# A change to a kernel

A Trainium2 kernel in raw Bass. Each change is traced through the code before it is run; then its result is given, and at the end why.

## The inputs

From the reference program:

~~~python
D_MODEL = 1024
BATCH = 1
SEQ = 512
DEPTH = 2
D_MIX = D_MODEL
N_DIRS = 2
DN_HEADS = 4
DN_DK = 128
DN_DV = 128
DN_KEY = DN_HEADS * DN_DK
DN_VAL = DN_HEADS * DN_DV
DN_CONV = 5
DN_CHUNK = 64
HY_WIDTH = D_MIX - DN_VAL
HY_ORDER = 2
HY_SHORT = 3
HY_EMB = 33
HY_FILTER_HIDDEN = 64
HY_DIRS = 2
HY_FAST_DECAY_PCT = 0.3
HY_SLOW_DECAY_PCT = 1.5
HY_DECAY_TARGET = 1e-2
D_FF = 2816
RMS_EPS = 1e-6
_O_Q = DN_KEY
_O_K = 2 * DN_KEY
_O_V = _O_K + DN_VAL
_O_Z = _O_V + DN_VAL
_O_B = _O_Z + N_DIRS * DN_HEADS
_O_A = _O_B + N_DIRS * DN_HEADS
D_IN = _O_A + 3 * HY_WIDTH
IN_SPLITS = (_O_Q, _O_K, _O_V, _O_Z, _O_B, _O_A)
N_MIXERS = 2
N_ATTN_LAYERS = (DEPTH + 1) // 2
N_POOL_LAYERS = DEPTH // 2
GRID_W = 64
EPS = 1e-6
HEAD_DIM = 64
N_HEADS = D_MODEL // HEAD_DIM
N_KV_HEADS = 4
GQA_GROUP = N_HEADS // N_KV_HEADS
Q_BLOCK = 128
ROPE_THETA = 10000.0
ROPE_PAIRS = HEAD_DIM // 4
QKV_DIM = (N_HEADS + 2 * N_KV_HEADS) * HEAD_DIM
POOL_WINDOWS = (2, 4, 8, 16)
MEM_LEN = 256
def setup_inputs(seed=0):
    out = dict(first_inputs(seed))
    for name, value in second_inputs(seed + 1).items():
        if name != "x":
            out[name + "_2"] = value
    return out
def setup_inputs(seed=0):
    import zlib
    import numpy as np
    out = dict(_drawn_inputs(seed))
    spreads = {}
    factors = {'ffn1_norm': 2.858,
     'dn_norm': 4.247,
     'hy_f_freq': 7.313,
     'hy_norm': 2.939,
     'ffn2_norm': 4.752,
     'attn_norm_2': 5.619,
     'attn_q_gain_2': 8.0,
     'attn_k_gain_2': 8.0,
     'xattn_norm_2': 7.494,
     'mem_norm_2': 5.213,
     'ffn_conv_b_2': 8.218,
     'pool_norm_2': 2.741,
     'pool_scale_2': 2.694,
     'ffn_norm_2': 3.156}
    for name, (base, spread) in spreads.items():
        noise = np.random.default_rng([zlib.crc32(name.encode()), seed]).standard_normal(out[name].shape)
        drawn = base * np.exp(spread * noise) if base else spread * noise
        out[name] = __import__('jax').numpy.asarray(drawn.astype(out[name].dtype))
    for name, factor in factors.items():
        out[name] = (out[name] * factor).astype(out[name].dtype)
    return out
~~~

## The kernel

This version passes the check below. Parts that the changes do not touch are left out, as marked.

~~~python
import math
from contextlib import ExitStack, contextmanager
import numpy as np
import concourse.bass as bass
from concourse import mybir
F32 = mybir.dt.float32
F32R = mybir.dt.float32r
ACT = mybir.ActivationFunctionType
ALU = mybir.AluOpType
AXIS = mybir.AxisListType
P = 128
T = 512
D = 1024
DEPTH = 2
KD = D // P
TT = T // P
D_FF = 2816
NF = D_FF // P
HEADS = 4
DIRS = 2
DN_CONV = 5
HY = 512
HYT = HY // P
ORDERS = 2
HY_CONV = 3
EMB = 33
HID = 64
EPS = 1e-6
A_HEADS, A_KV, A_DIM = 16, 4, 64
MEM = 256
MT = MEM // P
X_HEADS, X_DIM = 4, 256
POOL_WINDOWS = (2, 4, 8, 16)
C_FFN1, C_MIX, C_FFN2 = 0, 8, 16
C_DNCONV = 24
C_HYCONV = C_DNCONV + 12 * DN_CONV
C_HYBIAS = C_HYCONV + 12 * HY_CONV
# ... lines 38 to 41 left out
N_COLS = C_DTB + 8
C2_MIX, C2_X, C2_MEM, C2_FFN, C2_SCALE = 0, 8, 16, 24, 32
# ... lines 44 to 48 left out
class Stage:
    ended = []
    def __init__(self, nc, name, settle=False):
        self.nc, self.name, self.settle = nc, name, settle
        self.made = {}
        self.ctx, self.sems = ExitStack(), ExitStack()
        self.block = nc.Block(no_gpsimd_drain=True)
# ... lines 56 to 59 left out
    def sem(self, what):
        if what not in self.made:
            self.made[what] = self.sems.enter_context(self.nc.semaphore(f"{self.name}_{what}"))
        return self.made[what]
    def sb(self, name, shape, dtype=F32):
        return self.ctx.enter_context(self.nc.sbuf_tensor(f"{self.name}_{name}", shape, dtype))
# ... lines 66 to 81 left out
    def free():
# ... lines 83 to 85 left out
class Renamed:
    def __init__(self, stage, prefix):
        self.stage, self.prefix = stage, prefix
    def sem(self, what):
        return self.stage.sem(self.prefix + what)
class Steps:
    def __init__(self, eng, sem):
        self.eng, self.sem, self.count, self.base = eng, sem, 0, 0
    def then_wait(self, ins):
        ins.then_inc(self.sem, 1)
        self.count += 1
        self.eng.wait_ge(self.sem, self.base + self.count)
    @contextmanager
    def loop(self, i, turns, per_turn):
        before, self.base, self.count = self.base + self.count, self.base + self.count + i * per_turn, 0
        yield
        assert self.count == per_turn, self.count
        self.base, self.count = before + turns * per_turn, 0
def over_heads(ap, n):
    return ap.unsqueeze(2).broadcast_to([P, ap.shape[1], n])
def for_heads(ap, heads=HEADS):
    return ap.unsqueeze(1).broadcast_to([P, heads, ap.shape[1]])
# ... lines 108 to 113 left out
UNIT = 2 * KD * P
AHEAD = 4
# ... lines 116 to 118 left out
class Early:
    def __init__(self, nc, ctx, m, name, src, first, slots=(0, 1), kind=None, ahead=AHEAD):
        self.nc, self.m, self.src, self.first, self.slots, self.kind = nc, m, src, first, slots, kind
        self.ahead = ahead
        self.loaded = [ctx.enter_context(nc.semaphore(f"{name}_early{slot}")) for slot in range(2)]
        self.more = [ctx.enter_context(nc.semaphore(f"{name}_more{slot}")) for slot in range(2)] \
            if kind == "heads" else None
    def load(self, sp, S, turns=None):
        for slot in self.slots:
# ... lines 128 to 131 left out
        for slot in range(2):
            sp.wait_ge(S.sem("next_split"), slot + 1)
            sp.dma_start(self.m.w_raw[:, slot, :], self.src[self.first + 2 + slot]).then_inc(self.more[slot], 16)
    def split_act(self, act, S, used=None, slot=0):
# ... lines 136 to 139 left out
            .then_inc(S.sem("next_hi"), 1)
    def split_dve(self, dve, S, slot=0):
        dve.wait_ge(S.sem("next_hi"), slot + 1)
# ... lines 143 to 145 left out
    def second_act(self, act, S, used=None):
        if self.kind in ("pairs", "rows"):
            self.split_act(act, S, used, 1)
    def second_dve(self, dve, S):
        if self.kind in ("pairs", "rows"):
            self.split_dve(dve, S, 1)
    def products(self, pe, S, mean=None):
# ... lines 153 to 162 left out
                pe.wait_ge(S.sem("squares"), 1)
# ... lines 164 to 173 left out
            pe.wait_ge(S.sem("squares"), 1)
# ... lines 175 to 181 left out
            pe.wait_ge(S.sem("squares"), 1)
            token_squares_pe(nc, m, m.ssq, 0)
    def out_products(self, pe, S, slot, j, tiles=range(KD // 2, KD), start=True):
# ... lines 185 to 192 left out
        self.raw, self.hi, self.lo, self.early = m.w_raw, m.w_hi, m.w_lo, early
        for slot in range(2):
# ... lines 195 to 197 left out
    def loads(self, sp, S, src, first, turns, base, width=UNIT):
# ... lines 199 to 216 left out
    def split_act(self, act, nc, S, slot, turn, width=UNIT):
# ... lines 218 to 220 left out
    def split_dve(self, dve, nc, S, slot, turn, width=UNIT):
# ... lines 222 to 227 left out
def square_dve(nc, m, steps, d, done=None):
    steps.then_wait(nc.vector.tensor_tensor(m.sq[:, :], m.x[:, d, :], m.x[:, d, :], ALU.mult))
    last = nc.vector.tensor_tensor(m.ssq[:, :], m.ssq[:, :], m.sq[:, :], ALU.add)
    if done is None:
        steps.then_wait(last)
    else:
        last.then_inc(done, 1)
def mean_square(nc, m):
    return nc.tensor.matmul(m.bank[7][:, :], m.mean[:, :], m.ssq[:, :], start=True, stop=True)
def root_act(act, nc, m, S):
    nc.scalar.activation(m.root[:, :], m.bank[7][:, :], ACT.Sqrt, bias=m.eps[:, 0:1]).then_inc(S.sem("rms"), 1)
def inverse_dve(dve, nc, m, S, steps, clear=True):
    dve.wait_ge(S.sem("rms"), 1)
    refine_rsqrt(nc, steps, m.rb[:, :], m.root[:, :], m.bank[7][:, :], m.sq[:, :])
    if clear:
        steps.then_wait(nc.vector.memset(m.ssq[:, :], 0.0))
def refine_rsqrt(nc, steps, y, root, square, tmp, eps=EPS):
    steps.then_wait(nc.vector.reciprocal(y, root))
    steps.then_wait(nc.vector.tensor_tensor(tmp, y, y, ALU.mult))
    steps.then_wait(nc.vector.scalar_tensor_tensor(tmp, square, eps, tmp, op0=ALU.add, op1=ALU.mult))
    steps.then_wait(nc.vector.tensor_scalar(tmp, tmp, -0.5, 1.5, ALU.mult, ALU.add))
    steps.then_wait(nc.vector.tensor_tensor(y, y, tmp, ALU.mult))
def hidden_act(act, nc, m, S, d, gain):
    act.wait_ge(S.sem("x_new"), d + 1)
    nc.scalar.activation(m.h_hi[:, d, :], m.x[:, d, :], ACT.Copy, scale=gain(d)).then_inc(S.sem("next_h_hi"), 1)
def hidden_dve(dve, nc, m, S, d, gain):
    dve.wait_ge(S.sem("next_h_hi"), d + 1)
    nc.vector.scalar_tensor_tensor(m.h_lo[:, d, :], m.x[:, d, :], gain(d), m.h_hi[:, d, :].bitcast(F32),
                                   op0=ALU.mult, op1=ALU.subtract).then_inc(S.sem("next_h"), 1)
def residual_dve(dve, nc, m, S, steps, d, psum, scale, gain, free=None):
    xd = m.x[:, d, :]
    nc.vector.scalar_tensor_tensor(xd, psum, scale, xd, op0=ALU.mult, op1=ALU.add).then_inc(S.sem("x_new"), 1)
    dve.wait_ge(S.sem("x_new"), d + 1)
    if free is not None:
        dve.sem_inc(free, 1)
    if d < KD - 1:
        square_dve(nc, m, steps, d)
    if gain is not None:
# ... lines 266 to 272 stand in the diff
            pe.wait_ge(S.sem(f"{free}{slot}"), i + base + 1)
        begun = first == "out" or (first == "heads" and slot == 0)
        left = range(KD // 2) if first == "out" else range(HEADS_AHEAD, KD) if begun else range(KD)
        for j, k in [(j, k) for k in range(ring.early.ahead, KD) for j in range(2)] if first == "pairs" and slot == 0 else \
                [(j, k) for j in range(2) for k in left]:
            w_hi, w_lo = ring.tile(slot, j * KD + k)
            last = product3(nc, m.bank[bank + 2 * slot + j][:, :], w_hi, w_lo, *x_tiles(k),
# ... lines 280 to 285 stand in the diff
    for slot in range(2):
        dve.sem_inc(S.sem(f"{free}{slot}"), 1)
def out_stage(nc, m, early, name, w, first, gain, then, renorm=None):
    turns = KD // 4
    with Stage(nc, name) as S:
        ring = Ring(S, m, early)
        @S.block.sync
        def _(sp):
            if early.more is None:
                ring.loads(sp, S, w, first + 2, turns - 1, 1)
            then.load(sp, S, turns)
        @S.block.tensor
        def _(pe):
            if renorm is not None:
                mean_square(nc, m).then_inc(S.sem("mean_square"), 1)
            for i in range(turns):
                pair_pe(pe, nc, m, S, ring, i, 0, lambda k: (m.o_hi[:, k, :], m.o_lo[:, k, :]), bank=OUT_BANK,
                        first=early.kind if i == 0 else None)
            then.products(pe, S)
# ... lines 305 to 308 left out
                act.wait_ge(S.sem("mean_square"), 1)
# ... lines 310 to 323 left out
        def _(dve):
            steps = Steps(dve, S.sem("dve_steps"))
# ... lines 326 to 329 left out
            for i in range(turns):
                for slot in range(2):
                    for j in range(2):
# ... lines 333 to 337 left out
                        residual_dve(dve, nc, m, S, steps, d, m.bank[OUT_BANK + 2 * slot + j][:, :], 1.0, gain,
                                     S.sem(f"pair_free{slot}") if j else None)
                    if i + 1 < turns:
                        ring.split_dve(dve, nc, S, slot, i + 1)
                    elif slot == 0:
# ... lines 343 to 349 stand in the diff
    begun = PLAIN // 2
    th, kh, quarter = T // 2, KD // 2, KD // 2 * P
    first, later = slice(0, th), slice(th, T)
    P1, M5, U2, U3 = range(4)
    with Stage(nc, name) as S:
        ring = Ring(S, m, early)
# ... lines 356 to 364 left out
        def over(what, shape, offset, dtype=F32R, base=at):
# ... lines 366 to 371 left out
        for s, base in enumerate((at, beside_at)):
# ... lines 373 to 385 left out
        def _(sp):
            ring.loads(sp, S, w_pair, pair_first + 2, begun - 1, 1)
            with sp.Fori(0, turns - begun) as i:
                for s in range(2):
                    row = w_pair[pair_first + PLAIN + 2 * i + s]
                    sp.wait_ge(S.sem(f"w_split{s}"), i + begun)
                    sp.dma_start(m.w_raw[:, s, :], row).then_inc(S.sem(f"w_loaded{s}"), 16)
            ring.loads(sp, S, w_down, down_first, KD, turns, half_width)
            if then is not None:
                then.load(sp, S, turns + KD)
        @S.block.tensor
        def _(pe):
            h_tile = lambda k: (m.h_hi[:, k, :], m.h_lo[:, k, :])
# ... lines 399 to 408 left out
            def seven(s, k):
# ... lines 410 to 423 left out
                product(c, r3_hi[s], r3_lo[s], summed(3), start=False).then_inc(done, 1)
# ... lines 425 to 431 stand in the diff
            with pe.Fori(0, turns - begun) as i:
                for s in range(2):
                    seven(s, i)
            def down(d, b, i, split=False):
                pe.wait_ge(S.sem(f"down_free{b}"), i + 1)
# ... lines 437 to 451 left out
            for s in range(2):
                pe.wait_ge(S.sem(f"banks_free{s}"), turns + 1)
            then.products(pe, S)
# ... lines 455 to 460 stand in the diff
                nc.scalar.activation(gate[:, :], gate[:, :], ACT.Silu).then_inc(S.sem(f"gate_silu{s}"), 1)
            def split_next(slot, i, width):
# ... lines 463 to 555 left out
            then.second_act(act, S, (S.sem("w_used1"), turns + KD))
        @S.block.vector
        def _(dve):
            steps = Steps(dve, S.sem("dve_steps"))
            ring.begin_dve(dve, nc, S)
# ... lines 561 to 566 stand in the diff
                nc.vector.tensor_tensor(gate[:, :], m.bank[2 * slot][:, :], m.rb[:, :], ALU.mult)\
                    .then_inc(S.sem(f"gate_scaled{slot}"), 1)
# ... lines 569 to 724 left out
            for d in range(KD):
# ... lines 726 to 744 left out
                if d < KD - 1:
# ... lines 746 to 752 stand in the diff
    begun = CONV_PLAIN // 2
    th, kh, quarter = T // 2, KD // 2, KD // 2 * P
    first, later = slice(0, th), slice(th, T)
    P1, M5, U2, U3 = range(4)
    with Stage(nc, name) as S:
        ring = Ring(S, m, early)
# ... lines 759 to 767 left out
        def over(what, shape, offset, dtype=F32R, base=at):
# ... lines 769 to 780 left out
        gate, up = gate_s[:, 0, :], gate_s[:, 1, :]
# ... lines 782 to 787 stand in the diff
                m.band = nc.alloc_sbuf_tensor_at("band", [P, len(POOL_WINDOWS), TT, BAND], F32,
                                                 offset=m.arena_end - BAND_SIZE)
                sp.dma_start(m.band[:, :, :, :], band_src).then_inc(m.band_loaded, 16)
            ring.loads(sp, S, w_pair, pair_first + 2, begun - 1, 1)
            with sp.Fori(0, sevens) as r:
# ... lines 793 to 796 left out
                sp.dma_start(m.w_raw[:, 1, :], w_pair[pair_first + 2 * begun + 1 + 2 * r]).then_inc(S.sem("w_loaded1"), 16)
                sp.wait_ge(S.sem("w_used0"), r + begun)
                sp.dma_start(r3_raw[:, :], row[:, t3]).then_inc(S.sem("r3_loaded"), 16)
            ring.loads(sp, S, w_pair, pair_first + 2 * (turns - 1), 1, turns - 1)
# ... lines 801 to 806 stand in the diff
            def quarter_of(k0, tokens):
# ... lines 808 to 817 left out
                done, copied = S.sem("products"), S.sem("copied")
# ... lines 819 to 834 left out
            pair_pe(pe, nc, m, S, ring, 0, 0, h_tile, first="pairs", free="banks_free")
            for i in range(1, begun):
                pair_pe(pe, nc, m, S, ring, i, 0, h_tile, free="banks_free")
# ... lines 838 to 840 left out
                pair_pe(pe, nc, m, S, ring, r, begun, h_tile, free="banks_free", slots=(1,))
            pair_pe(pe, nc, m, S, ring, turns - 1, 0, h_tile, free="banks_free")
# ... lines 843 to 859 left out
            for slot in range(2):
                pe.wait_ge(S.sem(f"banks_free{slot}"), turns + 1)
# ... lines 862 to 869 stand in the diff
                row = w_pair[pair_first + 2 * begun + 2 * r].rearrange("p (a b q) -> p a b q", a=2, b=2)
                pool.wait_ge(S.sem("w_loaded0"), 16 * (r + begun))
                pool.dma_start(m.w_raw[:, 0, back].rearrange("p (a q) -> p a q", a=2), row[:, :, 0, :],
                               accum_op=ALU.add).then_inc(added, 16)
            pool.wait_ge(added, added_until + 16 * sevens)
        @S.block.scalar
        def _(act):
# ... lines 877 to 890 left out
                act.wait_ge(S.sem("products"), n)
# ... lines 892 to 980 left out
            for d in range(KD):
                for slot in range(2):
# ... lines 983 to 987 left out
                    elif slot == 0 and then is not None:
# ... lines 989 to 996 stand in the diff
            ring.begin_dve(dve, nc, S)
            free_banks(dve, S, "banks_free")
            for b in range(2):
                dve.sem_inc(S.sem(f"down_free{b}"), 1)
# ... lines 1001 to 1024 left out
                dve.wait_ge(S.sem("products"), 6 * r + 4)
# ... lines 1026 to 1175 left out
            steps.then_wait(nc.vector.memset(m.ssq[:, :], 0.0))
            for d in range(KD):
                b = d % 2
                if 0 < d < KD - 1:
                    ring.split_dve(dve, nc, S, 0, d + turns + 1, half_width)
# ... lines 1181 to 1191 stand in the diff
    m.o_hi = ctx.enter_context(nc.sbuf_tensor(f"{name}_o_hi", [P, KD, T], F32R))
# ... lines 1193 to 1204 left out
def token_squares_pe(nc, m, ssq, at):
    for t in range(TT):
        last = nc.tensor.matmul(m.bank[7][:, at + t:at + t + 1], ssq[:, t * P:(t + 1) * P], m.inv_d[:, 0:1],
                                start=True, stop=True)
    return last
def token_root_act(act, nc, m, S):
    nc.scalar.activation(m.rms[:, 0:TT], m.bank[7][:, 0:TT], ACT.Sqrt, bias=m.eps[:, 0:1]).then_inc(S.sem("rms"), 1)
def token_inverse_dve(dve, nc, m, S, steps):
    dve.wait_ge(S.sem("rms"), 1)
    refine_rsqrt(nc, steps, m.rinv[:, 0:TT], m.rms[:, 0:TT], m.bank[7][:, 0:TT], m.rtmp[:, 0:TT])
def rows_pe(pe, nc, m, S, ring, turn, banks, x_tile, tiles, waits=None, ahead=0):
    for slot in range(2):
# ... lines 1217 to 1232 left out
def attention(nc, m, io, early, gain, out_early, then):
    scale = float(A_DIM) ** -0.5
# ... lines 1235 to 1248 left out
    with ExitStack() as ctx:
        o_region(nc, ctx, m, "a")
        with Stage(nc, "attn") as S:
# ... lines 1252 to 1266 left out
            gain_qk = S.sb("gain", [P, 2, 2, A_DIM])
            ident = S.sb("ident", [P, P], F32R)
# ... lines 1269 to 1273 left out
            square = S.sb("square", [P, TT])
# ... lines 1275 to 1323 left out
                pe.wait_ge(S.sem("inverted"), 1)
# ... lines 1325 to 1356 left out
                def turn(h):
                    pe.wait_ge(S.sem("row_lo"), TT * 2 if h < 8 else TT * 3)
                    pe.wait_ge(S.sem("k_moved"), 2 * A_KV)
                    if h >= 1:
                        pe.wait_ge(S.sem("q_moved"), h)
                    for t in range(TT):
                        src = rot[:, h % 2, h // 2, t, :, :].rearrange("p two d -> p (two d)")
                        last = nc.tensor.matmul(m.bank[2][:, t * P:(t + 1) * P], src, ident[:, :], start=True, stop=True)
                    last.then_inc(S.sem("turned"), 1)
# ... lines 1366 to 1400 left out
                            .then_inc(S.sem("weighed"), 1)
# ... lines 1402 to 1429 left out
                    nc.scalar.activation(sqs[:, n % 2, 0:w], row_bank(c, t)[:, 0:w], ACT.Square).then_inc(S.sem("squared"), 1)
# ... lines 1431 to 1468 left out
                        act.wait_ge(S.sem("inverted"), 1)
# ... lines 1470 to 1499 left out
                        act.wait_ge(S.sem("weighed"), 2 * (TT * ((h - PROBS) // 2) + st + 1))
# ... lines 1501 to 1535 left out
                steps = Steps(pool, S.sem("pool_steps"))
# ... lines 1537 to 1584 left out
            def _(dve):
                steps = Steps(dve, S.sem("dve_steps"))
                ring.begin_dve(dve, nc, S)
                token_inverse_dve(dve, nc, m, S, steps)
                outer, inner, ms, tmp = (x[:, a:a + TT] for x, a in ((m.rinv, 0), (m.rinv, TT), (m.rtmp, TT), (m.rtmp, 2 * TT)))
# ... lines 1590 to 1594 left out
                nc.vector.tensor_tensor(square[:, :], outer, outer, ALU.mult).then_inc(S.sem("inverted"), 1)
                dve.wait_ge(S.sem("inverted"), 1)
# ... lines 1597 to 1604 left out
                    dve.wait_ge(S.sem("squared"), n + 1)
# ... lines 1606 to 1670 left out
                    dve.wait_ge(S.sem("turned"), h + 1)
# ... lines 1672 to 1699 left out
                        dve.wait_ge(S.sem("weighed"), 2 * TT * (j + 1))
# ... lines 1701 to 1717 left out
    scale = float(X_DIM) ** -0.5
# ... lines 1719 to 1721 left out
        def sb(name, shape, dtype=F32):
            return ctx.enter_context(nc.sbuf_tensor(f"x{i}_{name}", shape, dtype))
# ... lines 1724 to 1748 left out
            def _(sp):
                sp.dma_start(mem[:, :, :], io["mem_t"]).then_inc(S.sem("mem_loaded"), 16)
                ring.loads(sp, S, w, first + 2, 5, 1)
                out_early.load(sp, S, 6)
                out_early.load_more(sp, S)
# ... lines 1754 to 1777 left out
                    token_squares_pe(nc, m, mssq, 0).then_inc(mnorm.sem("mean_square"), 1)
# ... lines 1779 to 1815 left out
                        last.then_inc(S.sem("turned"), 1)
# ... lines 1817 to 1867 left out
                            act.wait_ge(S.sem("turned"), 2 * (h - 1))
# ... lines 1869 to 1874 left out
                        act.wait_ge(S.sem("turned"), 2 * h + st + 1)
# ... lines 1876 to 1895 left out
                    act.wait_ge(mnorm.sem("mean_square"), 1)
# ... lines 1897 to 1932 left out
                steps = Steps(dve, S.sem("dve_steps"))
# ... lines 1934 to 1950 left out
                    dve.wait_ge(mnorm.sem("rms"), 1)
# ... lines 1952 to 2056 left out
        for slot in range(2):
# ... lines 2058 to 2063 left out
        def _(sp):
            then.load(sp, S)
# ... lines 2066 to 2078 left out
                        pe.wait_ge(S.sem("x_new"), d - 2)
# ... lines 2080 to 2088 left out
                    pe.wait_ge(S.sem("squared"), d + 1)
# ... lines 2090 to 2104 left out
            act.wait_ge(S.sem("inverted"), 1)
# ... lines 2106 to 2114 left out
                nc.scalar.activation(m.normed[:, d % 2, :], m.x[:, d, :], ACT.Square).then_inc(S.sem("squared"), 1)
# ... lines 2116 to 2127 left out
            steps = Steps(dve, S.sem("dve_steps"))
            dve.wait_ge(S.sem("rms"), 1)
            refine_rsqrt(nc, steps, m.rinv[:, 0:TT], m.rms[:, 0:TT], m.bank[7][:, 0:TT], m.rtmp[:, 0:TT])
            dve.sem_inc(S.sem("inverted"), 1)
# ... lines 2132 to 2136 left out
                                               op0=ALU.mult, op1=ALU.add).then_inc(S.sem("x_new"), 1)
                dve.wait_ge(S.sem("x_new"), d + 1)
# ... lines 2139 to 2144 left out
    first = L * 14
# ... lines 2146 to 2571 left out
        def _(sp):
            sp.dma_start(skip[:, :], io["hy_skip"][L]).then_inc(S.sem("skip_loaded"), 16)
            for i in range(3):
                sp.dma_start(table[:, 2048 * i:2048 * (i + 1)], io["c_dft"][:, 2048 * i:2048 * (i + 1)])\
                    .then_inc(S.sem(f"dft{i}"), 16)
        @S.block.gpsimd
        def _(pool):
            nc.gpsimd.tensor_copy(gates_back[:, :, :], hy_t[:, HYT:3 * HYT, half:T][:, :, ::-1])\
                .then_inc(S.sem("turned_back"), 1)
# ... lines 2581 to 2784 left out
def delta_rule(nc, m, L, z_t, qkv_t, hy_rows, gates, made, then):
    with Stage(nc, f"delta{L}", settle=True) as S:
# ... lines 2787 to 2815 left out
        def sem(what, l):
            return S.sem(f"{what}{l}")
# ... lines 2818 to 2849 left out
        def _(sp):
            for l in range(DIRS):
                sp.wait_ge(sem("o_done", l), LAST)
                sp.wait_ge(sem("power_made", l), power("x2", LAST))
                sp.wait_ge(sem("p1", l), TT)
            then.load(sp, S)
# ... lines 2856 to 2866 left out
            def turn(bank, src, stop_sem):
                for h in range(HEADS):
                    last = nc.tensor.transpose(bank[:, h * P:(h + 1) * P], src[:, h, :], m.ident[:, :])
                last.then_inc(stop_sem, 1)
# ... lines 2871 to 2911 left out
            def squares(n):
                for l, b in enumerate(lanes):
                    wait("y_moved", l, n)
                    if n == 0:
                        pe.wait_ge(sem("kq_kept", l), 1)
                    product(b.bank[0], b.near, b.x, sem("power_made", l))
# ... lines 2918 to 3053 left out
        def _(act):
# ... lines 3055 to 3109 left out
            def squares(n):
                for l in range(DIRS):
                    wait("o_out", l, n)
                    nc.scalar.activation(sqs[:, :, tokens(chunk(l, n))], both[:, :, tokens(chunk(l, n))], ACT.Square)\
                        .then_inc(sem("squared", l), 1)
# ... lines 3115 to 3128 left out
            def root(n):
# ... lines 3130 to 3173 left out
        def _(dve):
# ... lines 3175 to 3297 left out
            def weighed(n, l):
# ... lines 3299 to 3371 left out
def persistent(nc, ctx):
    m = Group()
    def sb(name, shape, dtype=F32):
        return ctx.enter_context(nc.sbuf_tensor(name, shape, dtype))
# ... lines 3376 to 3412 left out
    m.w_hi = top("w_hi", [P, 2, UNIT], F32R)
# ... lines 3414 to 3419 stand in the diff
    return m
def column(m, L, first):
    return lambda k: m.cols[:, L * N_COLS + first + k:L * N_COLS + first + k + 1]
def column2(m, i, first):
    at = DEPTH * N_COLS + i * N_COLS2 + first
# ... lines 3425 to 3434 stand in the diff
        raw, hi, lo = (halves(w[:, 0, :]) for w in (m.w_raw, m.w_hi, m.w_lo))
        @S.block.sync
        def _(sp):
# ... lines 3438 to 3448 left out
            sp.dma_start(m.final[:, :], io["c_final"]).then_inc(S.sem("consts"), 16)
            sp.wait_ge(S.sem("consts"), 48)
        @S.block.tensor
        def _(pe):
            pe.wait_ge(S.sem("mean_made"), 1)
# ... lines 3454 to 3465 stand in the diff
            nc.gpsimd.memset(m.inv_d[:, 0:1], 1.0 / D)
            nc.gpsimd.memset(m.inv_d[:, 1:2], 1.0 / P)
            nc.gpsimd.memset(m.inv_d[:, 2:3], 1.0)
# ... lines 3469 to 3478 stand in the diff
            nc.scalar.activation(m.rtmp[:, 0:1], m.eps[:, :], ACT.Sqrt)
            def tile(k):
                if k % 2 == 0:
                    act.wait_ge(S.sem(f"x_loaded{k // 2}"), 16)
                nc.scalar.activation(m.h_hi[:, k, :], m.x[:, k, :], ACT.Copy, scale=gain(k)).then_inc(S.sem("next_h_hi"), 1)
            def square(k):
                nc.scalar.activation(squares[:, k, :], m.x[:, k, :], ACT.Square).then_inc(S.sem("squared"), 1)
# ... lines 3486 to 3489 left out
            nc.scalar.activation(hi[0], raw[0], ACT.Copy).then_inc(S.sem("next_hi"), 1)
# ... lines 3491 to 3493 left out
            nc.scalar.activation(hi[1], raw[1], ACT.Copy).then_inc(S.sem("second_half_hi"), 1)
# ... lines 3495 to 3506 stand in the diff
            dve.wait_ge(S.sem("gains"), 16)
            hidden_dve(dve, nc, m, S, 0, gain)
            hidden_dve(dve, nc, m, S, 1, gain)
            dve.wait_ge(S.sem("next_hi"), 1)
            weights_rest(0).then_inc(S.sem("next_split"), 1)
            for k in range(2, KD):
                if k == 4:
# ... lines 3514 to 3572 stand in the diff
            return ctx.enter_context(nc.sbuf_tensor(f"mix{L}_" + name, shape, F32))
        o_region(nc, ctx, m, f"mix{L}")
        gates = Group()
        gates.raw, gates.tmp, gates.ea = sb("raw", [P, TT, 16]), sb("tmp", [P, 4, TT, 8]), sb("ea", [P, 8])
# ... lines 3577 to 3598 left out
def program(nc, io, out):
    with ExitStack() as ctx:
        m = persistent(nc, ctx)
        def early(name, w, first, slots=(0, 1), kind=None, ahead=AHEAD):
            return Early(nc, ctx, m, name, io[w], first, slots, kind, ahead)
        ffn1 = early("ffn1_0", "w_gu1", 0, kind="pairs", ahead=KD - 1)
        begin(nc, m, io, column(m, 0, C_FFN1), ffn1)
        for L in range(DEPTH):
# ... lines 3607 to 3613 stand in the diff
                gated_ffn(nc, m, ffn2, f"ffn2_{L}", io["w_gu2"], L * NF, io["w_down2"], L * 2 * KD, 0.5,
                          column(m, L, C_FFN2), column(m, L + 1, C_FFN1), ffn1)
# ... lines 3616 to 3619 left out
        def conv_column(i):
            base = DEPTH * N_COLS + i * N_COLS2 + C2_CONV
            return lambda f, j: lambda tap: m.cols[:, bass.ds(base + (f * 2 + j) * 4 + tap, 1)]
        mix = qkv
        for i in range(DEPTH):
# ... lines 3625 to 3627 left out
            else:
                pool_mixer(nc, m, io, i, mix, column2(m, i, C2_X), proj)
            ffnc = early(f"ffnc{i}", "w_gu3", i * NF, kind="pairs")
            cross_attention(nc, m, io, i, proj, column2(m, i, C2_FFN), early(f"xout{i}", "w_xattn_o", 4 * i, kind="heads"), ffnc)
# ... lines 3632 to 3639 stand in the diff
def _pairs(w):
    t = _tiles(w)
    return t.reshape(-1, 2, P, w.shape[0]).transpose(0, 2, 1, 3).reshape(-1, P, 2 * w.shape[0])
# ... lines 3643 to 3701 left out
def _layout(i):
# ... lines 3703 to 3729 left out
    mix = (i["attn_norm_2"][0], i["pool_norm_2"][0])
# ... lines 3731 to 3749 left out
def kernel(**inputs):
    import concourse.bacc as bacc
    from concourse.bass_utils import run_bass_kernel_spmd
# ... lines 3753 to 3760 stand in the diff
~~~

## The check

Each version is built for the chip and then run in the instruction-level simulator with its race detector on. The run must end, and the outputs must be finite and agree with the reference within bounds. A version can fail by a data race, a semaphore race, a deadlock, NaN or inf, wrong values, a read of memory that it has not written, or a refusal by the build. The simulator fills memory that was never written with NaN and refuses most reads of bytes that still belong to an earlier tile.

## Change 1, to the kernel above

~~~diff
--- before.py
+++ after.py
@@ -266,7 +266,7 @@
         hidden_dve(dve, nc, m, S, d, gain)
     if d == KD - 1:
         square_dve(nc, m, steps, d, S.sem("squares"))
-def pair_pe(pe, nc, m, S, ring, i, base, x_tiles, first=None, free="pair_free", after=None, bank=0, slots=(0, 1)):
+def pair_pe(pe, nc, m, S, ring, i, base, x_tiles, first=None, free="pair_free", after=None, bank=0, slots=(0, 1), amid=None):
     for slot in slots:
         if first is None:
             pe.wait_ge(S.sem(f"w_split{slot}"), i + base + 1)
@@ -280,6 +280,8 @@
                             start=(k == 0 and not begun), stop=(k == left[-1]))
             if k == left[-1]:
                 last.then_inc(S.sem(f"w_used{slot}" if j else f"tile_done{slot}"), 1)
+            if amid is not None and (slot, j, k) == (1, 0, KD // 2 - 1):
+                amid()
         if after is not None:
             after(slot)
 def free_banks(dve, S, free="pair_free"):
@@ -343,7 +345,7 @@
                         then.split_dve(dve, S)
             then.second_dve(dve, S)
 PLAIN = 4
-def gated_ffn(nc, m, early, name, w_pair, pair_first, w_down, down_first, scale, own_gain, gain, then, inner=None):
+def gated_ffn(nc, m, early, name, w_pair, pair_first, w_down, down_first, scale, own_gain, gain, then, inner=None, opening=False):
     half = NF // 2
     half_width = half * P
     turns = NF // 2
@@ -425,7 +427,10 @@
                 pe.wait_ge(copied, 4 * k + 4)
                 product(a, t24_hi[s][:, 1, :], t24_lo[s][:, 1, :], quarter_of(kh, later), start=False)\
                     .then_inc(S.sem(f"w_used{s}"), 1)
-            pair_pe(pe, nc, m, S, ring, 0, 0, h_tile, first="pairs", free="banks_free")
+            def first_mean():
+                pe.wait_ge(S.sem("first_squares"), 1)
+                mean_square(nc, m).then_inc(S.sem("first_mean"), 1)
+            pair_pe(pe, nc, m, S, ring, 0, 0, h_tile, first="pairs", free="banks_free", amid=first_mean if opening else None)
             for i in range(1, begun):
                 pair_pe(pe, nc, m, S, ring, i, 0, h_tile, free="banks_free")
             pe.wait_ge(S.sem("sums_split"), 4)
@@ -455,6 +460,8 @@
         @S.block.scalar
         def _(act):
             ring.begin_act(act, nc, S)
+            if opening:
+                act.wait_ge(S.sem("first_mean"), 1)
             root_act(act, nc, m, S)
             def silu(s, i):
                 act.wait_ge(S.sem(f"gate_scaled{s}"), i + 1)
@@ -561,6 +568,8 @@
             free_banks(dve, S, "banks_free")
             for b in range(2):
                 dve.sem_inc(S.sem(f"down_free{b}"), 1)
+            if opening:
+                first_squares_dve(nc, m, S, steps)
             inverse_dve(dve, nc, m, S, steps, clear=False)
             def scaled_plain(slot, i):
                 dve.wait_ge(S.sem(f"tile_done{slot}"), i + 1)
@@ -746,7 +755,7 @@
                     ring.split_dve(dve, nc, S, 1, d + turns + 1, half_width)
             then.second_dve(dve, S)
 CONV_PLAIN = 6
-def conv_ffn(nc, m, early, name, w_pair, pair_first, w_down, down_first, scale, own_gain, gain, then, conv_column, band_src):
+def conv_ffn(nc, m, early, name, w_pair, pair_first, w_down, down_first, scale, own_gain, gain, then, conv_column, band_src, out):
     half = NF // 2
     half_width = half * P
     turns = NF // 2
@@ -782,6 +791,9 @@
         front, back = slice(0, 2 * quarter), slice(2 * quarter, 4 * quarter)
         r0, r1, t1, t3 = (slice(n * quarter, (n + 1) * quarter) for n in range(4))
         bank_a, bank_b, bank_c = (m.bank[b][:, first] for b in (0, 1, 6))
+        weighed = nc.alloc_sbuf_tensor_at(f"{name}_weighed", [P, KD, T], F32, offset=m.arena_end)
+        tokens_out = nc.alloc_sbuf_tensor_at(f"{name}_tokens_out", [P, TT, 2, T], F32, offset=m.arena_end + KD * T * 4)
+        turned_bank = [[m.bank[t] for t in range(TT)], [m.bank[b] for b in (6, 4, 5, 7)]]
         @S.block.sync
         def _(sp):
             if then is not None:
@@ -801,6 +813,17 @@
             ring.loads(sp, S, w_down, down_first, KD, turns, half_width)
             if then is not None:
                 then.load(sp, S, turns + KD)
+            else:
+                for t in range(TT - 1):
+                    sp.wait_ge(S.sem("front_out"), t + 1)
+                    sp.wait_ge(S.sem("back_out"), t + 1)
+                    sp.dma_start(out[:, t, :], tokens_out[:, t, :, :].rearrange("p a b -> p (a b)"))\
+                        .then_inc(S.sem("stored"), 16)
+                for side, what in enumerate(("front_out", "back_out")):
+                    sp.wait_ge(S.sem(what), TT)
+                    sp.dma_start(out[:, TT - 1, side * T:(side + 1) * T], tokens_out[:, TT - 1, side, :])\
+                        .then_inc(S.sem("stored"), 16)
+                sp.wait_ge(S.sem("stored"), 16 * (TT + 1))
         @S.block.tensor
         def _(pe):
             h_tile = lambda k: (m.h_hi[:, k, :], m.h_lo[:, k, :])
@@ -862,8 +885,30 @@
             if then is not None:
                 then.products(pe, S)
             else:
+                def turn(t, side):
+                    pe.wait_ge(S.sem("weighed"), KD // 2 * (side + 1))
+                    for k in range(KD // 2):
+                        last = nc.tensor.transpose(turned_bank[side][t][:, k * P:(k + 1) * P],
+                                                   weighed[:, side * (KD // 2) + k, t * P:(t + 1) * P], m.ident[:, :])
+                    last.then_inc(S.sem("turned"), 1)
+                def squares(src, start):
+                    for t in range(TT):
+                        last = nc.tensor.matmul(m.bank[7][:, t:t + 1], src[:, t * P:(t + 1) * P], m.inv_d[:, 0:1],
+                                                start=start, stop=not start, skip_group_check=True)
+                    return last
+                pe.wait_ge(S.sem("most_squares"), 1)
+                squares(m.ssq, True)
+                turn(0, 0)
+                turn(1, 0)
                 pe.wait_ge(S.sem("squares"), 1)
-                token_squares_pe(nc, m, m.ssq, 0)
+                squares(m.sq, False).then_inc(S.sem("mean_square"), 1)
+                turn(0, 1)
+                turn(1, 1)
+                turn(2, 0)
+                turn(2, 1)
+                turn(3, 0)
+                pe.wait_ge(S.sem("inverted"), 1)
+                turn(3, 1)
         @S.block.gpsimd
         def _(pool):
             with pool.Fori(0, sevens) as r:
@@ -989,8 +1034,20 @@
                         then.split_act(act, S, (S.sem("w_used0"), turns + KD))
                 if gain is not None:
                     hidden_act(act, nc, m, S, d, gain)
+                else:
+                    act.wait_ge(S.sem("x_new"), d + 1)
+                    nc.scalar.activation(weighed[:, d, :], m.x[:, d, :], ACT.Copy,
+                                         scale=m.final[:, KD + d:KD + d + 1]).then_inc(S.sem("weighed"), 1)
             if then is not None:
                 then.second_act(act, S, (S.sem("w_used1"), turns + KD))
+            else:
+                act.wait_ge(S.sem("mean_square"), 1)
+                token_root_act(act, nc, m, S)
+                act.wait_ge(S.sem("inverted"), 1)
+                for t in range(TT):
+                    act.wait_ge(S.sem("turned"), (3, 4, 6, 8)[t])
+                    nc.scalar.activation(tokens_out[:, t, 1, :], turned_bank[1][t][:, :], ACT.Copy,
+                                         scale=m.rinv[:, t:t + 1]).then_inc(S.sem("back_out"), 1)
         @S.block.vector
         def _(dve):
             steps = Steps(dve, S.sem("dve_steps"))
@@ -1181,11 +1238,29 @@
                 elif d and then is not None:
                     then.split_dve(dve, S)
                 dve.wait_ge(S.sem("w_used1"), d + turns + 1)
-                residual_dve(dve, nc, m, S, steps, d, m.bank[4 + b][:, :], scale, gain, S.sem(f"down_free{b}"))
+                if then is not None or d < KD - 2:
+                    residual_dve(dve, nc, m, S, steps, d, m.bank[4 + b][:, :], scale, gain, S.sem(f"down_free{b}"))
+                else:
+                    xd = m.x[:, d, :]
+                    nc.vector.scalar_tensor_tensor(xd, m.bank[4 + b][:, :], scale, xd, op0=ALU.mult, op1=ALU.add)\
+                        .then_inc(S.sem("x_new"), 1)
+                    dve.wait_ge(S.sem("x_new"), d + 1)
+                    if d == KD - 2:
+                        square_dve(nc, m, steps, d, S.sem("most_squares"))
+                        dve.wait_ge(S.sem("most_squares"), 1)
+                    else:
+                        nc.vector.tensor_tensor(m.sq[:, :], xd, xd, ALU.mult).then_inc(S.sem("squares"), 1)
                 if d < KD - 1:
                     ring.split_dve(dve, nc, S, 1, d + turns + 1, half_width)
             if then is not None:
                 then.second_dve(dve, S)
+            else:
+                token_inverse_dve(dve, nc, m, S, steps)
+                dve.sem_inc(S.sem("inverted"), 1)
+                for t in range(TT):
+                    dve.wait_ge(S.sem("turned"), (1, 2, 5, 7)[t])
+                    nc.vector.tensor_scalar(tokens_out[:, t, 0, :], turned_bank[0][t][:, :], m.rinv[:, t:t + 1], None,
+                                            ALU.mult).then_inc(S.sem("front_out"), 1)
 def o_region(nc, ctx, m, name):
     m.o_at = (nc.sbuf_base + 31) // 32 * 32
     assert m.o_at % GRID == 0, m.o_at
@@ -3414,6 +3489,10 @@
     m.h_lo = top("hidden_lo", [P, KD, T], F32R)
     m.h_hi = top("hidden_hi", [P, KD, T], F32R)
     m.arena_end = at
+    arena = (nc.sbuf_base + 31) // 32 * 32
+    m.squares = nc.alloc_sbuf_tensor_at("squares", [P, KD, T], F32, offset=arena + (2 * NF - KD) * T * 4)
+    m.square_pairs = nc.alloc_sbuf_tensor_at("square_pairs", [P, KD // 2, T], F32,
+                                             offset=arena + (2 * NF - KD - KD // 2) * T * 4)
     m.added, m.added_count = ctx.enter_context(nc.semaphore("conv_added")), 0
     m.band_loaded = ctx.enter_context(nc.semaphore("band_loaded"))
     m.bank = [ctx.enter_context(nc.psum_tensor(f"bank{b}", [P, T], F32)) for b in range(8)]
@@ -3425,10 +3504,16 @@
     return lambda k: m.cols[:, at + k:at + k + 1]
 def twice_gain(m):
     return lambda k: m.twice[:, k:k + 1]
+def first_squares_dve(nc, m, S, steps):
+    squares, pairs = m.squares, m.square_pairs
+    for n, k in enumerate(range(4, KD, 2)):
+        nc.vector.tensor_tensor(pairs[:, 2 + n, :], squares[:, k, :], squares[:, k + 1, :], ALU.add)
+    steps.then_wait(nc.vector.tensor_tensor(m.sq[:, :], pairs[:, 0, :], pairs[:, 1, :], ALU.add))
+    steps.then_wait(nc.vector.tensor_tensor(m.ssq[:, :], pairs[:, 2, :], pairs[:, 3, :], ALU.add))
+    nc.vector.tensor_tensor(m.ssq[:, :], m.ssq[:, :], m.sq[:, :], ALU.add).then_inc(S.sem("first_squares"), 1)
 def begin(nc, m, io, gain, then):
     with Stage(nc, "begin") as S:
-        squares = S.sb("squares", [P, KD, T])
-        pairs = S.sb("square_pairs", [P, KD // 2, T])
+        squares, pairs = m.squares, m.square_pairs
         def halves(ap):
             v = ap.rearrange("p (j k) -> p j k", j=2)
             return [v[:, :, h * T:(h + 1) * T] for h in range(2)]
@@ -3454,12 +3539,10 @@
             pe.wait_ge(S.sem("zeros"), 1)
             for _ in range(4):
                 nc.tensor.matmul(m.bank[6][:, :], m.mean[:, :], m.ssq[:, :], start=True, stop=True)
-            last = nc.tensor.matmul(m.bank[6][:, :], m.mean[:, :], m.ssq[:, :], start=True, stop=True)
-            last.then_inc(S.sem("idle_done"), 1)
-            then.products(pe, S)
+            nc.tensor.matmul(m.bank[6][:, :], m.mean[:, :], m.ssq[:, :], start=True, stop=True)
+            then.products(pe, S, mean=lambda: None)
         @S.block.gpsimd
         def _(pool):
-            steps = Steps(pool, S.sem("pool_steps"))
             nc.gpsimd.memset(m.eps[:, :], EPS).then_inc(S.sem("eps_made"), 1)
             nc.gpsimd.memset(m.mean[:, :], 1.0 / D).then_inc(S.sem("mean_made"), 1)
             nc.gpsimd.memset(m.ones[:, :], 1.0)
@@ -3469,10 +3552,7 @@
             nc.gpsimd.memset(m.inv_d[:, 3:4], 0.0)
             for k in range(2):
                 pool.wait_ge(S.sem("squared"), 2 * k + 2)
-                steps.then_wait(nc.gpsimd.tensor_tensor(pairs[:, k, :], squares[:, 2 * k, :], squares[:, 2 * k + 1, :],
-                                                        ALU.add))
-            nc.gpsimd.tensor_tensor(pairs[:, 2, :], pairs[:, 0, :], pairs[:, 1, :], ALU.add)\
-                .then_inc(S.sem("four_added"), 1)
+                nc.gpsimd.tensor_tensor(pairs[:, k, :], squares[:, 2 * k, :], squares[:, 2 * k + 1, :], ALU.add)
         @S.block.scalar
         def _(act):
             act.wait_ge(S.sem("eps_made"), 1)
@@ -3495,12 +3575,11 @@
             for k in range(4, KD):
                 tile(k)
                 square(k - 4)
-            for k in range(4, KD):
+            then.second_act(act, S)
+            for k in range(4, KD - 1):
                 square(k)
-            then.second_act(act, S)
         @S.block.vector
         def _(dve):
-            steps = Steps(dve, S.sem("dve_steps"))
             nc.vector.memset(m.ssq[:, :], 0.0).then_inc(S.sem("zeros"), 1)
             def weights_rest(h):
                 return nc.vector.tensor_tensor(lo[h], raw[h], hi[h].bitcast(F32), ALU.subtract)
@@ -3514,59 +3593,11 @@
                     dve.wait_ge(S.sem("second_half_hi"), 1)
                     weights_rest(1)
                 hidden_dve(dve, nc, m, S, k, gain)
-            dve.wait_ge(S.sem("idle_done"), 1)
-            for k in range(4, KD, 2):
-                dve.wait_ge(S.sem("squared"), k + 2)
-                sum_ = m.ssq[:, :] if k == 4 else m.sq[:, :]
-                steps.then_wait(nc.vector.tensor_tensor(sum_, squares[:, k, :], squares[:, k + 1, :], ALU.add))
-            steps.then_wait(nc.vector.tensor_tensor(m.ssq[:, :], m.ssq[:, :], m.sq[:, :], ALU.add))
-            dve.wait_ge(S.sem("four_added"), 1)
-            nc.vector.tensor_tensor(m.ssq[:, :], m.ssq[:, :], pairs[:, 2, :], ALU.add).then_inc(S.sem("squares"), 1)
+            nc.vector.tensor_tensor(squares[:, KD - 1, :], m.x[:, KD - 1, :], m.x[:, KD - 1, :], ALU.mult)
             then.second_dve(dve, S)
             dve.wait_ge(S.sem("consts"), 48)
             first = DEPTH * N_COLS + C2_MIX
             nc.vector.tensor_tensor(m.twice[:, :], m.final[:, 0:KD], m.cols[:, first:first + KD], ALU.mult)
-BESIDE = 2
-def final_norm(nc, m, name, which, out):
-    with Stage(nc, name, settle=True) as S:
-        @S.block.sync
-        def _(sp):
-            own = KD - BESIDE
-            for k in [*range(own - 2), own, own - 2, own - 1, *range(own + 1, KD)]:
-                sp.wait_ge(*(S.sem("x_new"), k + 1) if k < own else (S.sem("x_beside"), k - own + 1))
-                sp.dma_start(out[:, k, :], m.x[:, k, :]).then_inc(S.sem("stored"), 16)
-            sp.wait_ge(S.sem("stored"), 16 * KD)
-        @S.block.tensor
-        def _(pe):
-            pe.wait_ge(S.sem("inverse_diag"), 1)
-            for b in range(2):
-                nc.tensor.matmul(m.bank[b][:, :], m.ones[:, :], m.root, start=True, stop=True).then_inc(S.sem("spread"), 1)
-        @S.block.scalar
-        def _(act):
-            token_root_act(act, nc, m, S)
-            for k in range(KD - BESIDE, KD):
-                c = which * KD + k
-                nc.scalar.activation(m.x[:, k, :], m.x[:, k, :], ACT.Copy, scale=m.final[:, c:c + 1])\
-                    .then_inc(S.sem("x_weighed"), 1)
-            act.wait_ge(S.sem("spread"), 2)
-            nc.scalar.activation(m.rb[:, :], m.bank[1][:, :], ACT.Copy).then_inc(S.sem("spread_out"), 1)
-        @S.block.gpsimd
-        def _(pool):
-            pool.wait_ge(S.sem("spread_out"), 1)
-            for k in range(KD - BESIDE, KD):
-                pool.wait_ge(S.sem("x_weighed"), k - (KD - BESIDE) + 1)
-                nc.gpsimd.tensor_tensor(m.x[:, k, :], m.x[:, k, :], m.rb[:, :], ALU.mult).then_inc(S.sem("x_beside"), 1)
-        @S.block.vector
-        def _(dve):
-            steps = Steps(dve, S.sem("dve_steps"))
-            token_inverse_dve(dve, nc, m, S, steps)
-            nc.vector.tensor_tensor(m.diag[:, :, :], for_heads(m.ident[:, :], TT), over_heads(m.rinv[:, 0:TT], P),
-                                    ALU.mult).then_inc(S.sem("inverse_diag"), 1)
-            dve.wait_ge(S.sem("spread"), 1)
-            for k in range(KD - BESIDE):
-                c = which * KD + k
-                nc.vector.scalar_tensor_tensor(m.x[:, k, :], m.x[:, k, :], m.final[:, c:c + 1], m.bank[0][:, :],
-                                               op0=ALU.mult, op1=ALU.mult).then_inc(S.sem("x_new"), 1)
 def mixer(nc, m, io, L, early, gain, out_early, then):
     with ExitStack() as ctx:
         def sb(name, shape):
@@ -3607,7 +3638,7 @@
             mix_in, mix_out = early(f"mixin{L}", "w_in", L * 14, kind="pairs"), early(f"mixout{L}", "w_out", L * (KD // 2), kind="out")
             ffn2 = early(f"ffn2_{L}", "w_gu2", L * NF, kind="pairs")
             gated_ffn(nc, m, ffn1, f"ffn1_{L}", io["w_gu1"], L * NF, io["w_down1"], L * 2 * KD, 0.5,
-                      column(m, L, C_FFN1), column(m, L, C_MIX), mix_in)
+                      column(m, L, C_FFN1), column(m, L, C_MIX), mix_in, opening=(L == 0))
             mixer(nc, m, io, L, mix_in, column(m, L, C_FFN2), mix_out, ffn2)
             if L + 1 < DEPTH:
                 ffn1 = early(f"ffn1_{L + 1}", "w_gu1", (L + 1) * NF, kind="pairs")
@@ -3632,8 +3663,7 @@
             more = i + 1 < DEPTH
             mix = early("pool", "w_pool", 0, slots=(0,), kind="pool") if more else None
             conv_ffn(nc, m, ffnc, f"ffnc{i}", io["w_gu3"], i * NF, io["w_down3"], i * 2 * KD, 1.0,
-                     column2(m, i, C2_FFN), column2(m, i + 1, C2_MIX) if more else None, mix, conv_column(i), io["c_band"])
-        final_norm(nc, m, "norm2", 1, out)
+                     column2(m, i, C2_FFN), column2(m, i + 1, C2_MIX) if more else None, mix, conv_column(i), io["c_band"], out)
 def _tiles(w):
     k, n = w.shape
     return w.reshape(k // P, P, n // P, P).transpose(2, 1, 0, 3).reshape(n // P, P, k)
@@ -3753,8 +3783,8 @@
     arrays = _layout({k: np.asarray(v) for k, v in inputs.items()})
     nc = bacc.Bacc("TRN2", target_bir_lowering=False, num_devices=1, dynamic_dma_scratch_size=4096)
     io = {k: nc.dram_tensor("in_" + k, v.shape, F32, kind="ExternalInput").ap() for k, v in arrays.items()}
-    out = nc.dram_tensor("out_x", (P, KD, T), F32, kind="ExternalOutput").ap()
+    out = nc.dram_tensor("out_x", (P, TT, D), F32, kind="ExternalOutput").ap()
     program(nc, io, out)
     r = run_bass_kernel_spmd(nc, [{"in_" + k: v for k, v in arrays.items()}], core_ids=[0])
     y = r.results[0]["out_x"]
-    return np.ascontiguousarray(y.transpose(1, 0, 2).reshape(D, T).T)[None]
+    return np.ascontiguousarray(y.transpose(1, 0, 2).reshape(T, D))[None]
~~~

### Trace

1. Hunks in diff order.
 - `pair_pe`: new `amid`, fired at slot 1, j 0, k 3.
 - `gated_ffn`: `opening`; a mean matmul into bank 7 inside the first pair turn; `first_squares`, `first_mean`; ACT waits before its root; DVE calls `first_squares_dve`.
 - `conv_ffn`: argument `out`; `weighed` at `arena_end`, `tokens_out` 16384 bytes above; `turned_bank` lists banks 0-3 and 6, 4, 5, 7; stores on `front_out`/`back_out`.
 - `conv_ffn` PE tail: transposes into eight banks, and `squares` into bank 7 columns 0-3 in two passes.
 - `conv_ffn` ACT and DVE tails: weighing, root, scaled copies; special handling for d = 6 and 7.
 - `persistent`: `m.squares`, `m.square_pairs` at fixed offsets. `begin`: sums move out, `idle_done`, `four_added` go, square 7 moves to DVE.
 - `final_norm` removed; output shape (P, TT, D).

2. `amid`: for slot 1 with `first="pairs"`, the list is `(j, k)` for j in 0..1, k in `range(KD)`, so (1, 0, 3) occurs exactly once. The hook waits `first_squares` 1 and writes bank 7, while the pair turn uses banks 0-3. DVE reaches `first_squares_dve` after `begin_dve` and `free_banks`, and its printed lines wait only on its own `steps`. ACT waits `first_mean` before reading bank 7, and DVE waits `rms`. No circle is visible.

3. `first_squares_dve`: two adds write pairs 2 and 3, then `sq = pairs 0 + pairs 1` with a wait, then pairs 2 + 3 are read. Is the read of pairs 2 and 3 covered? The wait is on an instruction later than both adds on VectorE, whose queue the Trainium skill (PSUM page) states is strict FIFO, and that third instruction finishes before the read. `ssq + sq` follows two waited writes. The internal order closes.

4. Who writes pairs 0 and 1? GpSimd in `begin`: `nc.gpsimd.tensor_tensor(pairs[:, k, :], ...)`, now with no increment; `four_added` was the direct signal and is gone. The consumer is in the next stage, so only the stage boundary can order it, and that block is made with `no_gpsimd_drain=True`. The stage's exit lines are left out, so this remains a possible race, not a shown one. Squares 0-6 come from ACT (k 0-3 in the interleaved loop, 4-6 after it), and square 7 from DVE. Pool waits `squared` 2 and 4, both met.

5. Fixed places: squares start at arena + 36 * 2048 = 73728 and end at 90112; pairs take 65536 to 73728. These sit inside 44 tiles of 2048 bytes. The overlays of `gated_ffn` are left out, so whether another early write lands there cannot be told. In `begin` the former stage buffers are replaced by these, and the last PE warm-up reads `m.ssq` before the next stage's DVE writes it, again across the stage boundary.

6. `weighed`: `h_hi` is the last `top` allocation, of 8 * 512 * 4 = 16384 bytes, so `weighed` covers `h_hi` and `tokens_out` covers `h_lo`. Is `h_hi` still read? ACT writes `weighed[0]` after `x_new` 1, which DVE raises after `w_used1` of a down turn; all pair products precede that on PE. Closed by that wait. PE waits for `weighed` 4 or 8 before transposing.

7. Turn counts: (0,0)=1, (1,0)=2, (0,1)=3, (1,1)=4, (2,0)=5, (2,1)=6, (3,0)=7, (3,1)=8. DVE waits 1, 2, 5, 7 for front; ACT waits 3, 4, 6, 8 for back. Both agree. Bank 4 is overwritten by (1,1) and bank 5 by (2,1) after `weighed` 8, hence after both residual reads. Bank 7 is overwritten by (3,1) after `inverted`, hence after ACT's and DVE's reads. `down_free` loses increments for d = 6 and 7, but each bank's four uses need values 1 to 4, given by the initial one and three frees.

8. `m.sq` and `m.ssq`: for d = 6, `square_dve` adds to `ssq` and raises `most_squares`; DVE waits for it. For d = 7 only `m.sq` is rewritten, and `squares` is raised. PE reads `ssq` after the first signal, `sq` after the second. No later write to either precedes the reads. The sums supplied are right: tiles 0-6 and tile 7.

9. Now the two passes in bank 7. First pass: `start=start` is True for t = 0, 1, 2, 3, each writing one column `m.bank[7][:, t:t + 1]`. Second pass: `start=not True`, that is False, over the same columns. Does each column still accumulate at the second pass? The Trainium skill's PSUM page says a first matmul clears written-bits over the whole 2 KiB bank in the quadrants it writes, not only over its own columns, and that a later matmul without that flag overwrites where the bit is clear.
 - t = 0: bits cleared, column 0 set.
 - t = 1: the whole bank is cleared, so column 0 is lost; column 1 set.
 - t = 2: only column 2 is set. t = 3: only column 3 is set.
 The outputs cover all 128 partitions, so all quadrants take part.

10. Between the passes, `turn(0, 0)` and `turn(1, 0)` write banks 0 and 1, which leave bank 7's bits alone. The second pass then meets bits 0, 0, 0, 1. Columns 0, 1 and 2 are overwritten by tile 7's share alone; column 3 adds. `skip_group_check=True` on both passes asks for the group check to be skipped and changes no bit. The old `token_squares_pe` used start and stop on each column and never accumulated, so it did not depend on these bits.

11. Consequence: for tokens 0 to 383 the mean square holds 128 of 1024 channels. `token_root_act` and `token_inverse_dve` both take that column, so they agree with each other, and `rinv` comes out about sqrt(8) = 2.8 times too large where tiles are alike. The values are finite and positive because of EPS. `tokens_out` scales by this `rinv`, so three quarters of the output rows are wrong.

12. Stores: `front_out` and `back_out` reach t + 1 before each of three row stores, then two half stores; the final wait of 80 matches five DMAs of 16. The host transpose from (P, TT, D) to (T, D) matches token t * 128 + p.

13. Weighing: the written-bit loss follows on every schedule from printed lines; the unsignalled GpSimd pair sums are a possible race that rests on unprinted stage code. The expected failure is finite output with wrong scale for the first 384 tokens.

Verdict before the run: it gives wrong values (chance of passing: 7 in 100).

### Result

The version failed with a data race.

~~~text
RaceCondition: Single-core race (core 0)
READ(square_pairs_55) without proper synchronization with prior op WRITE(square_pairs_55) which is Pool instruction #13, but this READ is only synchronized with Pool instructions through #6.
Prior Instruction I-140 :  PL TensorTensor wait:S[begin_squared]>=2 out=[dt.float32@square_pairs_55_set:[[2048, 128], [1, 512]]] in=[dt.float32@squares_54_set:[[4096, 128], [1, 512]], dt.float32@squares_54_set+512:[[4096, 128], [1, 512]]] op=AluOpType.add 
Current Instruction I-1282 : DVE TensorTensor out=[dt.float32@sq_set:[[512, 128], [1, 512]]] in=[dt.float32@square_pairs_55_set:[[2048, 128], [1, 512]], dt.float32@square_pairs_55_set+512:[[2048, 128], [1, 512]]] op=AluOpType.add  update:S[ffn1_0_dve_steps]++1
~~~

## Trying a fix

Step 4 found this: Pool #13, I-140, sums squares 0 and 1 into pairs 0 without a signal; DVE I-1282 reads pairs 0 and 1. DVE must wait for both Pool sums before `begin` ends. The separate accumulation fault of steps 9 and 10 is mended too.

~~~diff
--- before.py
+++ after.py
@@ -895,5 +895,5 @@
                     for t in range(TT):
                         last = nc.tensor.matmul(m.bank[7][:, t:t + 1], src[:, t * P:(t + 1) * P], m.inv_d[:, 0:1],
-                                                start=start, stop=not start, skip_group_check=True)
+                                                start=(start and t == 0), stop=not start, skip_group_check=True)
                     return last
                 pe.wait_ge(S.sem("most_squares"), 1)
@@ -3553,5 +3553,6 @@
             for k in range(2):
                 pool.wait_ge(S.sem("squared"), 2 * k + 2)
-                nc.gpsimd.tensor_tensor(pairs[:, k, :], squares[:, 2 * k, :], squares[:, 2 * k + 1, :], ALU.add)
+                nc.gpsimd.tensor_tensor(pairs[:, k, :], squares[:, 2 * k, :], squares[:, 2 * k + 1, :], ALU.add)\
+                    .then_inc(S.sem("pairs_added"), 1)
         @S.block.scalar
         def _(act):
@@ -3596,4 +3597,5 @@
             nc.vector.tensor_tensor(squares[:, KD - 1, :], m.x[:, KD - 1, :], m.x[:, KD - 1, :], ALU.mult)
             then.second_dve(dve, S)
+            dve.wait_ge(S.sem("pairs_added"), 2)
             dve.wait_ge(S.sem("consts"), 48)
             first = DEPTH * N_COLS + C2_MIX
~~~

Two Pool increments meet DVE's wait of 2, so both pair writes precede I-1282; Pool needs only ACT's first four squares, so no circle appears. In bank 7 only the first matmul clears bits, columns 1 to 3 overwrite, and the second pass adds to all four. The risks are another race hidden in the unprinted stage boundary or arena overlays, and the added semaphore. Passing is more likely than not. Chance of passing: 77 in 100.

The patched version failed with a data race.

~~~text
PsumBankConflict: PSUM bank conflict (core 0): DVE READ(bank7) and the earlier PE WRITE(bank7) both use PSUM bank 7, partitions 0-31, and nothing orders them: the earlier instruction is PE instruction #19229 and engine DVE is only synchronized with PE instructions through #19213. Two engines may not access one 2048-byte PSUM bank within the same 32-partition quadrant at the same time, reads included and whether or not their bytes overlap (here partitions 0-127 on PE and 0-127 on DVE): the bank is one single-ported RAM per partition and the hardware does not arbitrate. On trn2 the NEFF runs to completion and NRT reports TRAINIUM_NC_ERROR_TYPE_PSUM_COLLISION (NRT_EXEC_COMPLETED_WITH_ERR, code 1004), a colliding read can return corrupted data and a colliding Activation or DVE write is mostly dropped; measured for every pairing of a PE write, an Activation read or write and a DVE read or write in one block, clean across quadrants and across banks. Order the two with a semaphore wait, or put them on different banks. (neuron-cc's scheduler fences such pairs, in a pass concourse does not ru
~~~

### A second try, on top of the first

The run no longer shows the pair race; the first fault is gone, and another that it hid now shows. DVE reads bank 7, and PE #19229 wrote it, while DVE is ordered only through PE #19213. From the last down product, four matmuls of the first `squares`, eight transposes and four matmuls of the second make exactly 16. So DVE reads before `mean_square` orders it. `token_inverse_dve` waits `rms` 1, but the head of `conv_ffn` very likely raised that same semaphore already, through `root_act`, in left-out lines. `token_root_act` makes it 2. The change set this off by moving the call into that stage; steps 7 and 11 missed it. DVE must wait for 2 there. The helper stays as it is, since `attention` needs 1.

~~~diff
--- before.py
+++ after.py
@@ -1256,4 +1256,5 @@
                 then.second_dve(dve, S)
             else:
+                dve.wait_ge(S.sem("rms"), 2)
                 token_inverse_dve(dve, nc, m, S, steps)
                 dve.sem_inc(S.sem("inverted"), 1)
~~~

At 2 the wait covers the root in the tail, which follows `mean_square`, so DVE reads both `m.rms` and bank 7 after PE #19229. No circle arises, because ACT and PE reach that point without `inverted`. The count rests on one earlier root in the left-out head: none would hang, two would leave the race. The values, with the mended bit clearing, are still unseen, which is the main remaining risk. Chance of passing: 85 in 100.

The patched version passed the check.

The run confirms that both races are gone and the values agree; the patched version was not run on a chip. It cures the races with one wait each, the first together with Pool's two new increments, and gives up no part of the change, only DVE's freedom to end `begin` before Pool's sums. The bit-clearing edit was not tested alone. "DVE must wait for both Pool sums before `begin` ends" is too strong: a semaphore outliving the stage could carry the wait. The earlier root in `conv_ffn` was guessed at left-out lines; the pass bears it out, since DVE's wait for 2 would hang if the tail's root were the only increment of `rms`.

## Why change 1 failed

First fault: a read needs a synchronised path from the write; the rule is the checker's. Before the change, Pool's own `steps` and DVE's wait on `four_added` gave that path inside `begin`. The stage end does not replace them: its block has `no_gpsimd_drain=True`.

Second fault: a wait for at least a count is met as soon as earlier increments of the same semaphore reach that count, so a wait that is to cover a later increment of it has to name the new total. Before the change `final_norm` was a stage of its own, with semaphores named after it, so 1 there meant the final root.

A chip could be harmed by both. The Trainium skill (overview page) says that engines run in parallel and synchronise only through semaphores, so a late Pool add would leave stale bytes in the mean square. Its PSUM page makes a TensorE write and a VectorE read of one bank and quadrant at once a collision, and DVE could also refine from an old root. Neither was run on a chip.

The trace in hindsight. Step 4 found the first race, but called it "a possible race, not a shown one", and step 13 ranked it below the written-bit loss. Printed code pointed the other way: `no_gpsimd_drain=True`, the deleted `four_added` wait, and no other Pool signal after the memsets.

The second race was missed. Step 11 has `token_root_act` and `token_inverse_dve` agree. Step 7 concludes from `inverted` that (3,1) overwrites bank 7 after ACT's read; that was false, because DVE could raise `inverted` before ACT's root in the tail. Neither step asks what `rms` already stood at. `root_act` and `token_root_act` raise the same name, and the tail now shares a stage with a head whose lines are left out; that was the place to doubt.

Step 13 also ignored when each fault is met. The first race lies in `ffn1_0`, the first stage after `begin`; the wrong values arise in the tail of the last `conv_ffn` and show only when outputs are compared. The race detector stops the run before that.

The written-bit fault of steps 9 to 11 follows from the rule that step 9 quotes. The patched version clears once, so all four columns keep their bits for the second pass. No run compared outputs without that edit, so those wrong values were not observed.

To carry over. When a change moves a read into a later stage and drops the producer's increment, check that the stage boundary or another signal still orders the producer's write before the read; here `no_gpsimd_drain=True` left Pool writes open. When it moves a helper into another stage, recount the helper's semaphore there: a wait for 1 may be met already. Rank a race in an early stage above wrong values that show only at the output.
